# Final combine stage: layer-norm statistics of the expert sum moved from VectorE to ScalarE

A Trainium2 kernel in raw Bass, reviewed for correctness before it was run.

## The reference

~~~python
import math
import jax
import jax.numpy as jnp
from jax import lax
import numpy as np
D_MODEL = 1024
BATCH = 1
SEQ = 1024
DEPTH = 2
DEC_BATCH = 8
DEC_SEQ = 1
PAST_LEN = 2048
PAGE_SIZE = 128
D_A = D_MODEL // 2
HEAD_A = 64
H_A = D_A // HEAD_A
W_LORA = 32
A_LORA = 64
G_LORA = 96
RWKV_COLS = 3 * D_A + W_LORA + A_LORA + G_LORA
D_B = D_MODEL - D_A
HEAD_B = 64
H_B = D_B // HEAD_B
KV_HEADS = 2
Q_PER_KV = H_B // KV_HEADS
SWA_COLS = D_B + 2 * KV_HEADS * HEAD_B
PROJ_COLS = RWKV_COLS + SWA_COLS
WINDOW = 128
N_BUCKETS = 32
MAX_EXACT = 16
REL_MAX_DIST = 128
POOL_WINDOWS = (2, 4, 8, 16)
N_POOL_GROUPS = len(POOL_WINDOWS)
POOL_GROUP = D_MODEL // N_POOL_GROUPS
POOL_KEEP = max(POOL_WINDOWS) - 1
N_EXPERTS = 16
N_GROUPS = 4
EXPERTS_PER_GROUP = N_EXPERTS // N_GROUPS
TOP_K = 2
D_FF = 256
N_EVEN = (DEPTH + 1) // 2
N_ODD = DEPTH // 2
ALPHA = (2.0 * DEPTH) ** 0.25
BETA = (8.0 * DEPTH) ** -0.25
LN_EPS = 1e-5
LNX_EPS = 64e-5
NEG_INF = -1e30
kernel_name = 'hybrid_rwkv7_swa_pool_moe_step'
def layer_norm(x, g, b, eps=LN_EPS):
    xf = x.astype(jnp.float32)
    mu = xf.mean(-1, keepdims=True)
    var = jnp.square(xf - mu).mean(-1, keepdims=True)
    return ((xf - mu) * lax.rsqrt(var + eps) * g + b).astype(x.dtype)
def wkv7_scan(r, decay, k, v, a, b, S0):
    xs = tuple(jnp.moveaxis(t, 1, 0) for t in (r, decay, k, v, a, b))
    def step(S, inp):
        r_t, w_t, k_t, v_t, a_t, b_t = inp
        sa = jnp.einsum('bhij,bhj->bhi', S, a_t)
        S = S * w_t[:, :, None, :] + sa[..., None] * b_t[:, :, None, :] + v_t[..., None] * k_t[:, :, None, :]
        return S, jnp.einsum('bhij,bhj->bhi', S, r_t)
    S, ys = lax.scan(step, S0, xs)
    return jnp.moveaxis(ys, 0, 1), S
def rwkv7_mixer(m, S0, w0, w_w2, a0, w_a2, w_g2, k_k, k_a, r_k, lnx_g, lnx_b):
    Bn, T, _ = m.shape
    m = m.astype(jnp.float32)
    r, k, v, wd, ad, gd = jnp.split(m, [D_A, 2 * D_A, 3 * D_A, 3 * D_A + W_LORA, 3 * D_A + W_LORA + A_LORA], axis=-1)
    w_log = -jax.nn.softplus(-(w0 + jnp.tanh(wd) @ w_w2)) - 0.5
    decay = jnp.exp(-jnp.exp(w_log))
    a = jax.nn.sigmoid(a0 + ad @ w_a2)
    g = jax.nn.sigmoid(gd) @ w_g2
    heads = lambda t: t.reshape(Bn, T, H_A, HEAD_A)
    kk = heads(k * k_k)
    kk = kk / jnp.maximum(jnp.linalg.norm(kk, axis=-1, keepdims=True), 1e-12)
    k = k * (1.0 + (a - 1.0) * k_a)
    r, k, v, a, decay = heads(r), heads(k), heads(v), heads(a), heads(decay)
    y, S = wkv7_scan(r, decay, k, v, -kk, kk * a, S0.astype(jnp.float32))
    mu = y.mean(-1, keepdims=True)
    var = jnp.square(y - mu).mean(-1, keepdims=True)
    y = ((y - mu) * lax.rsqrt(var + LNX_EPS)).reshape(Bn, T, D_A) * lnx_g + lnx_b
    bonus = jnp.sum(r * k * r_k, axis=-1, keepdims=True) * v
    return (y + bonus.reshape(Bn, T, D_A)) * g, S
def t5_bucket(dist):
    n = jnp.maximum(dist, 0)
    scaled = jnp.log(jnp.maximum(n, MAX_EXACT).astype(jnp.float32) / MAX_EXACT) / math.log(REL_MAX_DIST / MAX_EXACT)
    large = jnp.minimum(MAX_EXACT + (scaled * (N_BUCKETS - MAX_EXACT)).astype(jnp.int32), N_BUCKETS - 1)
    return jnp.where(n < MAX_EXACT, n, large)
def window_attention(qb, kb, vb, q_pos, k_pos, sinks, rel_bias):
    s = jnp.einsum('bnqhgd,bnkhd->bnhgqk', qb, kb).astype(jnp.float32) * (HEAD_B ** -0.5)
    dist = q_pos[:, :, None] - k_pos[:, None, :]
    valid = (dist >= 0) & (dist <= WINDOW) & (k_pos[:, None, :] >= 0)
    nb, nq, nk = dist.shape
    bias = jnp.moveaxis(rel_bias.astype(jnp.float32)[t5_bucket(dist)], -1, 1).reshape(nb, KV_HEADS, Q_PER_KV, nq, nk)
    s = jnp.where(valid[None, :, None, None], s + bias[None], NEG_INF)
    sink = sinks.astype(jnp.float32).reshape(1, 1, KV_HEADS, Q_PER_KV, 1)
    m = jnp.maximum(s.max(-1), sink)
    p = jnp.exp(s - m[..., None])
    p = p / (p.sum(-1) + jnp.exp(sink - m))[..., None]
    return jnp.einsum('bnhgqk,bnkhd->bnqhgd', p, vb.astype(jnp.float32))
def swa_mixer(q, k, v, k_buf, v_buf, start_pos, sinks, rel_bias):
    Bn, T, _ = q.shape
    q = q.reshape(Bn, T, KV_HEADS, Q_PER_KV, HEAD_B)
    k = k.reshape(Bn, T, KV_HEADS, HEAD_B)
    v = v.reshape(Bn, T, KV_HEADS, HEAD_B)
    if k_buf is None:
        nb = T // WINDOW
        def band(t):
            cur = t.reshape(Bn, nb, WINDOW, KV_HEADS, HEAD_B)
            prev = jnp.concatenate([jnp.zeros_like(cur[:, :1]), cur[:, :-1]], axis=1)
            return jnp.concatenate([prev, cur], axis=2)
        qb = q.reshape(Bn, nb, WINDOW, KV_HEADS, Q_PER_KV, HEAD_B)
        kb, vb = band(k), band(v)
        q_pos = start_pos + jnp.arange(T).reshape(nb, WINDOW)
        k_pos = jnp.concatenate([q_pos - WINDOW, q_pos], axis=1)
        k_all, v_all = k, v
    else:
        w_buf = k_buf.shape[1]
        k_all = jnp.concatenate([k_buf.astype(k.dtype), k], axis=1)
        v_all = jnp.concatenate([v_buf.astype(v.dtype), v], axis=1)
        qb, kb, vb = q[:, None], k_all[:, None], v_all[:, None]
        q_pos = (start_pos + jnp.arange(T))[None]
        k_pos = (start_pos - w_buf + jnp.arange(w_buf + T))[None]
    o = window_attention(qb, kb, vb, q_pos, k_pos, sinks, rel_bias)
    return o.reshape(Bn, T, D_B), k_all[:, -WINDOW:], v_all[:, -WINDOW:]
def even_mixer(x, prev_row, S0, k_buf, v_buf, start_pos, prm, i):
    w_in = prm['w_in'][i]
    proj = x @ w_in
    pr = proj[..., :RWKV_COLS]
    prev = (prev_row.astype(x.dtype) @ w_in[:, :RWKV_COLS])[:, None]
    shifted = jnp.concatenate([prev, pr[:, :-1]], axis=1)
    mixed = pr + prm['tshift_mu'][i] * (shifted - pr)
    y_a, S = rwkv7_mixer(mixed, S0, prm['decay_w0'][i], prm['decay_w2'][i], prm['iclr_a0'][i], prm['iclr_a2'][i],
                         prm['gate_w2'][i], prm['k_k'][i], prm['k_a'][i], prm['r_k'][i], prm['lnx_g'][i], prm['lnx_b'][i])
    q, ks, vs = jnp.split(proj[..., RWKV_COLS:], [D_B, D_B + KV_HEADS * HEAD_B], axis=-1)
    y_b, k_new, v_new = swa_mixer(q, ks, vs, k_buf, v_buf, start_pos, prm['attn_sinks'][i], prm['rel_bias'])
    out = jnp.concatenate([y_a.astype(x.dtype), y_b.astype(x.dtype)], axis=-1) @ prm['w_out'][i]
    return out, x[:, -1], S, k_new, v_new
def pool_mixer(x, buf, start_pos, w_pool, pool_scale):
    Bn, T, D = x.shape
    xcat = x if buf is None else jnp.concatenate([buf.astype(x.dtype), x], axis=1)
    L = xcat.shape[1]
    base = start_pos - (L - T)
    cs = jnp.concatenate([jnp.zeros((Bn, 1, D), jnp.float32), jnp.cumsum(xcat.astype(jnp.float32), axis=1)], axis=1)
    t = jnp.arange(L - T, L)
    pos = base + t
    hi = cs[:, L - T + 1:]
    means = []
    for gi, w in enumerate(POOL_WINDOWS):
        cols = slice(gi * POOL_GROUP, (gi + 1) * POOL_GROUP)
        lo = jnp.take(cs[..., cols], jnp.maximum(t + 1 - w, 0), axis=1)
        cnt = jnp.minimum(w, pos + 1).astype(jnp.float32)[None, :, None]
        means.append((hi[..., cols] - lo) / cnt)
    pooled = jnp.concatenate(means, axis=-1) - x.astype(jnp.float32)
    mixed = jnp.einsum('btgc,gcd->btgd', pooled.reshape(Bn, T, N_POOL_GROUPS, POOL_GROUP),
                       w_pool.astype(jnp.float32)).reshape(Bn, T, D)
    return (mixed * pool_scale).astype(x.dtype), xcat[:, -POOL_KEEP:]
def moe_ffn(x, w_router, b_router, w_gate, w_up, w_down):
    Bn, T, D = x.shape
    xt = x.reshape(Bn * T, D)
    probs = jax.nn.softmax((xt @ w_router).astype(jnp.float32) + b_router, axis=-1)
    group_score = lax.top_k(probs.reshape(-1, N_GROUPS, EXPERTS_PER_GROUP), TOP_K)[0].sum(-1)
    best_group = jnp.argmax(group_score, axis=-1)
    in_group = (jnp.arange(N_EXPERTS) // EXPERTS_PER_GROUP)[None, :] == best_group[:, None]
    vals, idx = lax.top_k(jnp.where(in_group, probs, -1.0), TOP_K)
    gates = vals / vals.sum(-1, keepdims=True)
    dense_gate = jnp.sum(jax.nn.one_hot(idx, N_EXPERTS, dtype=jnp.float32) * gates[..., None], axis=1)
    y = jnp.zeros(xt.shape, jnp.float32)
    for e in range(N_EXPERTS):
        h = jax.nn.silu(xt @ w_gate[e]) * (xt @ w_up[e])
        y = y + dense_gate[:, e:e + 1] * (h @ w_down[e]).astype(jnp.float32)
    return y.astype(x.dtype).reshape(Bn, T, D)
def trunk(x, start_pos, st_rwkv, st_shift, c_k, c_v, st_pool, prm):
    Bn = x.shape[0]
    fresh = st_rwkv is None
    new_S, new_shift, new_k, new_v, new_pool = [], [], [], [], []
    for layer in range(DEPTH):
        i = layer // 2
        if layer % 2 == 0:
            S0 = jnp.zeros((Bn, H_A, HEAD_A, HEAD_A), jnp.float32) if fresh else st_rwkv[i]
            prev = jnp.zeros((Bn, D_MODEL), x.dtype) if fresh else st_shift[i]
            kb = None if fresh else c_k[i]
            vb = None if fresh else c_v[i]
            h, last, S, kn, vn = even_mixer(x, prev, S0, kb, vb, start_pos, prm, i)
            new_S.append(S)
            new_shift.append(last)
            new_k.append(kn)
            new_v.append(vn)
        else:
            h, pn = pool_mixer(x, None if fresh else st_pool[i], start_pos, prm['w_pool'][i], prm['pool_scale'][i])
            new_pool.append(pn)
        x = layer_norm(ALPHA * x + h, prm['ln_mix_g'][layer], prm['ln_mix_b'][layer])
        f = moe_ffn(x, prm['w_router'], prm['b_router'], prm['w_ex_gate'][layer], prm['w_ex_up'][layer], prm['w_ex_down'][layer])
        x = layer_norm(ALPHA * x + f, prm['ln_ffn_g'][layer], prm['ln_ffn_b'][layer])
    return x, jnp.stack(new_S), jnp.stack(new_shift), jnp.stack(new_k), jnp.stack(new_v), jnp.stack(new_pool)
def setup_inputs(seed: int = 0) -> dict:
    key = jax.random.key(seed)
    k = jax.random.split(key, 33)
    f32 = jnp.float32
    nrm = lambda kk, shape, s=1.0: s * jax.random.normal(kk, shape, f32)
    win_buf = min(WINDOW, PAST_LEN)
    head_profile = jnp.linspace(-6.0, 0.0, HEAD_A, dtype=f32)
    return {
        'x_prompt': nrm(k[0], (BATCH, SEQ, D_MODEL)),
        'x_sample': nrm(k[1], (DEC_BATCH, DEC_SEQ, D_MODEL)),
        'state_rwkv': nrm(k[2], (N_EVEN, DEC_BATCH, H_A, HEAD_A, HEAD_A), 0.3),
        'state_shift': nrm(k[3], (N_EVEN, DEC_BATCH, D_MODEL)),
        'cache_swa_k': nrm(k[4], (N_EVEN, DEC_BATCH, win_buf, KV_HEADS, HEAD_B)),
        'cache_swa_v': nrm(k[5], (N_EVEN, DEC_BATCH, win_buf, KV_HEADS, HEAD_B)),
        'state_pool': nrm(k[6], (N_ODD, DEC_BATCH, POOL_KEEP, D_MODEL)),
        'w_in': nrm(k[7], (N_EVEN, D_MODEL, PROJ_COLS), D_MODEL ** -0.5),
        'tshift_mu': jax.random.uniform(k[8], (N_EVEN, RWKV_COLS), f32),
        'decay_w0': jnp.tile(head_profile, (N_EVEN, H_A)) + nrm(k[9], (N_EVEN, D_A), 0.1),
        'decay_w2': nrm(k[10], (N_EVEN, W_LORA, D_A), 0.1),
        'iclr_a0': nrm(k[11], (N_EVEN, D_A), 0.2),
        'iclr_a2': nrm(k[12], (N_EVEN, A_LORA, D_A), A_LORA ** -0.5),
        'gate_w2': nrm(k[13], (N_EVEN, G_LORA, D_A), G_LORA ** -0.5),
        'k_k': 0.85 + nrm(k[14], (N_EVEN, D_A), 0.05),
        'k_a': 1.0 + nrm(k[15], (N_EVEN, D_A), 0.05),
        'r_k': nrm(k[16], (N_EVEN, H_A, HEAD_A), 0.1),
        'lnx_g': 1.0 + nrm(k[17], (N_EVEN, D_A), 0.1),
        'lnx_b': nrm(k[18], (N_EVEN, D_A), 0.1),
        'attn_sinks': nrm(k[19], (N_EVEN, H_B), 0.5),
        'rel_bias': nrm(k[20], (N_BUCKETS, H_B), 0.5),
        'w_out': nrm(k[21], (N_EVEN, D_MODEL, D_MODEL), D_MODEL ** -0.5 * BETA),
        'w_pool': nrm(k[22], (N_ODD, N_POOL_GROUPS, POOL_GROUP, POOL_GROUP), POOL_GROUP ** -0.5 * BETA),
        'pool_scale': 1.0 + nrm(k[23], (N_ODD, D_MODEL), 0.1),
        'ln_mix_g': 1.0 + nrm(k[24], (DEPTH, D_MODEL), 0.1),
        'ln_mix_b': nrm(k[25], (DEPTH, D_MODEL), 0.1),
        'ln_ffn_g': 1.0 + nrm(k[26], (DEPTH, D_MODEL), 0.1),
        'ln_ffn_b': nrm(k[27], (DEPTH, D_MODEL), 0.1),
        'w_router': nrm(k[28], (D_MODEL, N_EXPERTS), D_MODEL ** -0.5),
        'b_router': nrm(k[29], (N_EXPERTS,), 0.01),
        'w_ex_gate': nrm(k[30], (DEPTH, N_EXPERTS, D_MODEL, D_FF), D_MODEL ** -0.5),
        'w_ex_up': nrm(k[31], (DEPTH, N_EXPERTS, D_MODEL, D_FF), D_MODEL ** -0.5),
        'w_ex_down': nrm(k[32], (DEPTH, N_EXPERTS, D_FF, D_MODEL), D_FF ** -0.5 * BETA),
    }
def reference(x_prompt, x_sample, state_rwkv, state_shift, cache_swa_k, cache_swa_v, state_pool,
              w_in, tshift_mu, decay_w0, decay_w2, iclr_a0, iclr_a2, gate_w2, k_k, k_a, r_k, lnx_g, lnx_b,
              attn_sinks, rel_bias, w_out, w_pool, pool_scale, ln_mix_g, ln_mix_b, ln_ffn_g, ln_ffn_b,
              w_router, b_router, w_ex_gate, w_ex_up, w_ex_down):
    prm = dict(w_in=w_in, tshift_mu=tshift_mu, decay_w0=decay_w0, decay_w2=decay_w2, iclr_a0=iclr_a0,
               iclr_a2=iclr_a2, gate_w2=gate_w2, k_k=k_k, k_a=k_a, r_k=r_k, lnx_g=lnx_g, lnx_b=lnx_b,
               attn_sinks=attn_sinks, rel_bias=rel_bias, w_out=w_out, w_pool=w_pool, pool_scale=pool_scale,
               ln_mix_g=ln_mix_g, ln_mix_b=ln_mix_b, ln_ffn_g=ln_ffn_g, ln_ffn_b=ln_ffn_b,
               w_router=w_router, b_router=b_router, w_ex_gate=w_ex_gate, w_ex_up=w_ex_up, w_ex_down=w_ex_down)
    y_prompt, rwkv_p, shift_p, k_p, v_p, pool_p = trunk(x_prompt, 0, None, None, None, None, None, prm)
    y_sample, rwkv_s, shift_s, k_s, v_s, pool_s = trunk(x_sample, PAST_LEN, state_rwkv, state_shift,
                                                        cache_swa_k, cache_swa_v, state_pool, prm)
    return (y_prompt, y_sample, rwkv_p, rwkv_s, shift_p, shift_s, k_p, k_s, v_p, v_s, pool_p, pool_s)
_drawn_inputs = setup_inputs
def setup_inputs(seed=0):
    import zlib
    import numpy as np
    out = dict(_drawn_inputs(seed))
    spreads = {}
    factors = {'attn_sinks': 8.0}
    for name, (base, spread) in spreads.items():
        noise = np.random.default_rng([zlib.crc32(name.encode()), seed]).standard_normal(out[name].shape)
        drawn = base * np.exp(spread * noise) if base else spread * noise
        out[name] = jnp.asarray(drawn.astype(out[name].dtype))
    for name, factor in factors.items():
        out[name] = (out[name] * factor).astype(out[name].dtype)
    return out
~~~

## The kernel before

This version passed the check below.

Parts that the change does not touch are left out, as marked.

~~~python
from contextlib import ExitStack
import math
import concourse.bass as bass
from concourse import mybir
import numpy as np
F32 = mybir.dt.float32
I32 = mybir.dt.int32
U32 = mybir.dt.uint32
ACT = mybir.ActivationFunctionType
ALU = mybir.AluOpType
AX = mybir.AxisListType.X
P = 128
D = 1024
KD = D // P
T = 1024
NT = T // P
NS = 8
TT = T + NS
TC = TT + NS
PC = TT + 1
S0C = T + 1
DA = 512
HD = 64
HA = DA // HD
WL, AL, GL = 32, 64, 96
KVH = 2
QPK = 4
WIN = 128
NBUCK = 32
NEG = -1e30
POOLW = (2, 4, 8, 16)
KEEP = 15
E = 16
RG, RW = 3, 32
NG = 4
EPG = E // NG
FF = 256
ALPHA = (2.0 * 2) ** 0.25
LN_EPS = 1e-5
LNX_EPS = 64e-5
CH = 64
SC0 = (T // CH) * (CH + 1)
UW = SC0 + NS
DECAY = math.exp(-0.5)
TILES = NT + 1
HALF = P // 2
NBLK = (2 * TT + E * HALF) // P
MOST = -(-TT // HALF)
EARLY = 2
SETS = 4
T_HALVES = NBLK + 1
T_ENDS = 2 * T_HALVES
T_LAST = T_ENDS + E
T_LEN = T_LAST + 1
# ... lines 55 to 65 left out
class Memory:
# ... lines 67 to 76 left out
    def sb(self, name, shape, dt=F32):
        return self.ctx.enter_context(self.nc.sbuf_tensor(f"{self.stage}_{name}", shape, dt))
    def psum(self, name, shape):
        return self.ctx.enter_context(self.nc.psum_tensor(f"{self.stage}_{name}", shape, F32))
    def sem(self, name):
        self.sems.append(self.nc.alloc_semaphore(f"{self.stage}_{name}"))
# ... lines 83 to 87 left out
def project_attend(nc, io, pr, A, B, U, pq, vec, keep, const):
    w_in = io["w_in"][0]
    NR = 3 * DA
    HW = 256
    QC = NR + WL + AL + GL
    H, VW = KVH * QPK, 384
    SC = HD ** -0.5
    R = NS * H
# ... lines 96 to 100 left out
    NW = 3
    Q_SLABS = (1, 2)
    LORA_SLAB = 6
# ... lines 104 to 107 left out
    PLAIN = 6
    LAST = 3 * len(tiles) - 1
    cuts = [(0, 384), (384, 384), (768, 264)]
    V_ROWS = 7
    SCORES, EXPS, TURNED = 16, 18, 21
    S_KEYS, S_SCORES, S_ROWS, S_MAX, S_EXP, S_NORM, S_PROBS, S_OUT, S_TAKEN = (18, 21), (23, 24), 27, 27, 29, 30, 33, (35, 36), 38
    SQUARES, NORMS, LORA, SMALL = 37, 41, 46, 47
    INVERSES = tuple(42 + c if c < 9 else 43 + c for c in range(12))
    SUMS, KEYS = (48, 50, 52, 54), (51, 55, 56, 57)
    WIDE = 48
    H_ACT = 4
    with Memory(nc, "pj") as m:
# ... lines 120 to 192 left out
        def _(sp):
# ... lines 194 to 240 left out
            for h in range(H):
                src = io["bias_scratch"][h, WIN - 1:WIN - 1 + P * (VW - 1)].rearrange("(p x) -> p x", x=VW - 1)[:, 0:2 * WIN]
                sp.dma_start(bias[:, h, :], src).then_inc(q["bias_rd"], 16)
            load_slab(3)
            sp.wait_ge(q["v_tr"], 1)
# ... lines 246 to 465 left out
        def _(act):
# ... lines 467 to 530 left out
            def sample_exps():
                act.wait_ge(q["mx"], 1)
                nc.scalar.activation(sp_[:, :], ss[:, :], ACT.Exp, bias=sst[:, 2:3], accum_out=sst[:, 3:4])
                nc.scalar.activation(sst[:, 4:5], sink[:, :], ACT.Exp, bias=sst[:, 2:3]).then_inc(q["sex"], 1)
            def sample_taken():
                act.wait_ge(q["so"], 2)
# ... lines 537 to 541 left out
            def square(t):
# ... lines 543 to 546 left out
                if t == 3:
                    act.wait_ge(s_bw, 16)
                nc.scalar.activation(A[:, t, :], pr[:, 4 + t, :], ACT.Square, scale=vec["k_k"][:, t:t + 1]).then_inc(s_sq, 1)
            def lora():
                act.wait_ge(s_mix, 3 * (place[12] - PLAIN) + 3)
                nc.scalar.activation(pr[GL:P, 12, :], pr[GL:P, 12, :], ACT.Tanh).then_inc(s_lora, 1)
                nc.scalar.activation(pr[0:GL, 12, :], pr[0:GL, 12, :], ACT.Sigmoid)
            for i, (_, _, mrows, tile) in enumerate(tiles):
                for third, (t0, _, n, _) in enumerate(thirds):
# ... lines 556 to 561 left out
                    else:
                        act.wait_ge(s_mm, at + 1)
                        nc.scalar.activation(pr[0:mrows, tile, t0:t0 + n], product(at)[:, 1:1 + n], ACT.Identity,
                                             scale=omu[0:mrows, tile:tile + 1]).then_inc(s_now, 1)
                    if at == 2:
                        act.wait_ge(s_bp, 1)
# ... lines 568 to 602 left out
        def _(dve):
# ... lines 604 to 619 left out
            def masked_scores(n, half):
# ... lines 621 to 627 left out
                for v in range(KVH):
                    src = pb[:, v, :].rearrange("p (m k) -> p m k", m=2)
                    h0 = 4 * half + v
                    stt(out=s[:, u, h0:h0 + 3:2, lo:], in0=src[:, :, lo:], scalar=SC,
                        in1=bias[:, h0:h0 + 3:2, lo:], op0=ALU.mult, op1=ALU.add).then_inc(q["masked"], 1)
                dve.wait_ge(q["masked"], 4 * n + 2 * half + 2)
                hs = slice(4 * half, 4 * half + 4)
# ... lines 635 to 642 left out
            def normalise(n):
                lo, u = (0 if n else P), n % 2
                dve.wait_ge(q["ex"], n + 1)
                link(tt(st[:, u, 5, :], st[:, u, 2, :], st[:, u, 4, :], ALU.add))
                nc.vector.reciprocal(st[:, u, 5, :], st[:, u, 5, :]).then_inc(q["inv"], 1)
                dve.wait_ge(q["inv"], n + 1)
                tt(s[:, u, 0:H_ACT, lo:], s[:, u, 0:H_ACT, lo:],
# ... lines 650 to 757 left out
def rwkv_chunks(nc, io, pr, A, B, U_, pq, w_swa, s_swa, const):
    HALF = CH // 2
    NLEV = 5
    with Memory(nc, "rc") as m:
# ... lines 762 to 768 left out
        X = m.sb("X", [P, 2, 4, CH])
        XT = m.sb("XT", [P, 2, 4, 2, CH])
        Z = m.sb("Z", [P, 2, 4, 2, HALF])
        RT = m.sb("RBT_RKT", [P, 2, 2, 4, 2, CH])
        MV = m.sb("MV", [P, DA])
        UV = m.sb("U_V", [P, 2, 2, DA])
        MVAS = m.sb("MV_AS", [P, DA])
        ST = m.sb("ST", [P, 2, 4, HD])
        SD = m.sb("ST_decayed", [P, 4, HD])
        HR, HH = HD // 2, HD // 4
        S = pq[:, 4:6, :].rearrange("p t s -> p (t s)")[:, 0:HR * HD].rearrange("p (i j) -> p i j", j=HD)
        W = pr[:, 13, 0:HH * HD].rearrange("p (i j) -> p i j", j=HD)
# ... lines 781 to 790 left out
        names = ("ex ft bke er erc vr vrc ab bka x0 xe0 xe0b lc rr rrc z zc x xe xt xc mv mvc as asc u uc"
                 " sd s sc y yc start so soc out"
                 " pre st rows_tr rows_cp rows_wr rows_rd step0 step1 ys yd ydr ytr").split()
        q = {k: m.sem(k) for k in names}
        block = m.block()
# ... lines 796 to 829 left out
        def _(act):
            def exps(n):
                if n:
                    act.wait_ge(q["ft"], 2 * n)
                nc.scalar.activation(inv[:, :, :].rearrange("p t (h s) -> p t h s", h=2), decays(n, 1), ACT.Exp,
                                     scale=DECAY).then_inc(q["ex"], 1)
                act.wait_ge(q["ex"], 2 * n + 2)
                both = U_[:, :, 2 * (CH + 1) * n:2 * (CH + 1) * (n + 1)]
                nc.scalar.activation(both, both, ACT.Exp, scale=-DECAY).then_inc(q["ex"], 1)
            def take_x(n, lev):
                act.wait_ge(q["xt"], NLEV * n + lev + 1)
# ... lines 841 to 867 left out
            def take_sample_rows(j):
                act.wait_ge(q["rows_tr"], j + 1)
                nc.scalar.copy(vrow[j], pb[0:NS, 2, :]).then_inc(q["rows_cp"], 1)
            nc.scalar.activation(ends[:, :, :], U_[:, :, CH:SC0:CH + 1], ACT.Exp, scale=-DECAY).then_inc(q["ex"], 1)
            exps(0)
            nc.scalar.activation(sample_decay[:, :, :], U_[:, :, SC0:UW], ACT.Exp, scale=-DECAY).then_inc(q["pre"], 1)
            for n in range(NT):
                take_x(n, 0)
# ... lines 876 to 1346 left out
class PoolMixInputs:
    def __init__(self, nc, io, m, late):
        self.sem = m.sem("pool_mix_inputs")
        self.g_ffn, self.b_ffn, self.g_mix, self.b_mix = [late[:, i, :] for i in range(4)]
        self.w, self.scale = m.sb("w_pool", [P, KD, 256]), m.sb("pool_scale", [P, D])
        self.wr = m.sb("w_router", [P, KD, RW])
        self.hist = m.sb("history", [NS * KEEP, D])
# ... lines 1354 to 1357 left out
        self.loads = [(self.g_ffn, row("ln_ffn_g", 0)), (self.b_ffn, row("ln_ffn_b", 0)),
                      (self.g_mix, row("ln_mix_g", 1)), (self.b_mix, row("ln_mix_b", 1)),
                      (self.scale[:, :], io["pool_scale"].to_broadcast([P, D])),
                      (self.wr[:, :, 0:E], io["w_router"].rearrange("(k p) e -> p k e", p=P)),
                      (self.wr[:, :, E:RW], io["w_router"].rearrange("(k p) e -> p k e", p=P)),
# ... lines 1363 to 1368 left out
def combine_pool_mix(nc, io, xr, gates, slots, lg, pm, s_stored, const):
    ORDER = [NT] + list(range(NT))
    with Memory(nc, "cm") as m:
# ... lines 1372 to 1375 left out
        stb = m.sb("stats_b", [P, 2, 18])
        eps = m.sb("eps", [P, 1])
        alpha_i = m.sb("alpha_ident", [P, P])
        part = m.sb("logit_parts", [RG * RW, P])
        sel = m.sb("group_sums", [RG * RW, E])
        pb = m.psum("pb", [P, 8, 512])
        LN = "res st var root rs g x".split()
        qa = {k: m.sem(f"a_{k}") for k in LN}
        qb = {k: m.sem(f"b_{k}") for k in LN}
        q = {k: m.sem(k) for k in "eps alpha sel first wscaled band feats tr cp rp rpc rl ev zero keep".split()}
        s_r = [m.sem(f"rows{i}") for i in range(TILES)]
        block = m.block()
        steps = range(-1, TILES + 4)
        def x_(j):
            return xr[0:rows(ORDER[j]), ORDER[j], :]
        def live(j):
            return 0 <= j < TILES
        @block.gpsimd
        def _(pool):
            nc.gpsimd.memset(eps[:, :], LN_EPS).then_inc(q["eps"], 1)
            nc.gpsimd.memset(lg[:, NT, :], 0.0).then_inc(q["zero"], 1)
            def gather(j):
# ... lines 1398 to 1407 left out
        def _(sp):
# ... lines 1409 to 1413 left out
            for j in range(TILES):
                sp.wait_ge(qb["x"], j + 1)
                sp.dma_start(io["x_stored"][P * ORDER[j]:P * ORDER[j] + rows(ORDER[j]), :], x_(j)).then_inc(s_stored, 16)
            sp.wait_ge(q["keep"], 48)
        @block.tensor
        def _(pe):
# ... lines 1420 to 1438 left out
            def products(j):
# ... lines 1440 to 1447 left out
                for gi in range(4):
                    at = pb[0:n, 2 + gi // 2, 256 * (gi % 2):256 * (gi % 2) + 256]
                    mm(at, alpha_i[0:n, 0:n], x_(j)[:, 256 * gi:256 * gi + 256], start=True, stop=False)
                    for k in range(2):
                        last = mm(at, feats[:, j % 2, 2 * gi + k, 0:n], pm.w[:, 2 * gi + k, :], start=False, stop=(k == 1))
                last.then_inc(qb["res"], 1)
            def transposes(j):
                i = ORDER[j]
# ... lines 1456 to 1488 left out
        def _(act):
            act.wait_ge(q["eps"], 1)
            def first_gate(j):
                i = ORDER[j]
                n = rows(i)
                act.wait_ge(s_r[i], 32)
                nc.scalar.activation(r[0:n, i, 0, :], r[0:n, i, 0, :], ACT.Identity,
                                     scale=gates[0:n, i, 0:1]).then_inc(q["first"], 1)
            def copy_x(j):
                n = rows(ORDER[j])
# ... lines 1499 to 1503 left out
            def copy_feats(j):
                n = rows(ORDER[j])
                act.wait_ge(q["band"], j + 1)
                if j >= 2:
                    act.wait_ge(qb["res"], j - 1)
                nc.scalar.copy(feats[:, j % 2, :, 0:n], pb[:, 0:2, :].rearrange("p b (k t) -> p (b k) t", k=4)[:, :, 0:n])\
                    .then_inc(q["feats"], 1)
# ... lines 1511 to 1517 left out
            for s in steps:
                if live(s - 3):
                    copy_x(s - 3)
                if live(s - 2):
                    norm_root(nc, act, qb, s - 2, rows(ORDER[s - 2]), stb, eps)
                if live(s):
                    copy_feats(s)
                if live(s - 3):
                    copy_parts(s - 3)
                if live(s + 1):
                    norm_root(nc, act, qa, s + 1, rows(ORDER[s + 1]), sta, eps)
                if live(s + 2):
                    first_gate(s + 2)
        @block.vector
        def _(dve):
            stt = nc.vector.scalar_tensor_tensor
            dve.wait_ge(pm.sem, pm.all)
            nc.vector.tensor_tensor(pm.w[:, :, :].rearrange("p (g k) n -> p g k n", g=4),
                                    pm.w[:, :, :].rearrange("p (g k) n -> p g k n", g=4),
                                    pm.scale[:, :].rearrange("p (g n) -> p g n", g=4).unsqueeze(2).to_broadcast([P, 4, 2, 256]),
                                    ALU.mult).then_inc(q["wscaled"], 1)
            dve.wait_ge(q["zero"], 1)
            def gather_residual(j):
# ... lines 1541 to 1543 left out
                dve.wait_ge(q["first"], j + 1)
                stt(out=x_(j), in0=r2, scalar=gates[0:n, i, 1:2], in1=r1, op0=ALU.mult, op1=ALU.add).then_inc(qa["res"], 1)
            def mixed(j):
                return pb[0:rows(ORDER[j]), 2:4, :].rearrange("p b n -> p (b n)")
# ... lines 1548 to 1551 left out
            for s in steps:
                if live(s - 2):
                    norm_stats(nc, dve, qb, s - 2, mixed(s - 2), stb)
                    if s - 2 == 0:
                        dve.wait_ge(q["keep"], 32)
                    elif s - 2 == TILES - 1:
                        dve.wait_ge(q["keep"], 48)
                    norm_centre(nc, dve, qb, s - 2, x_(s - 2), mixed(s - 2), stb, pm.g_mix)
                if live(s + 1):
                    gather_residual(s + 1)
                    norm_stats(nc, dve, qa, s + 1, x_(s + 1), sta)
                    norm_centre(nc, dve, qa, s + 1, x_(s + 1), x_(s + 1), sta, pm.g_ffn)
                if live(s - 4):
                    take_logits(s - 4)
                if live(s - 2):
                    norm_finish(nc, dve, qb, s - 2, x_(s - 2), stb, pm.b_mix)
                if live(s + 1):
                    norm_finish(nc, dve, qa, s + 1, x_(s + 1), sta, pm.b_ffn)
def norm_stats(nc, dve, q, j, src, st):
    n, s = src.shape[0], st[:, j % 2, :]
    dve.wait_ge(q["res"], j + 1)
    for h in range(2):
        last = nc.vector.bn_stats(s[0:n, 6 * h:6 * h + 6], src[:, 512 * h:512 * h + 512])
    last.then_inc(q["st"], 1)
    dve.wait_ge(q["st"], j + 1)
    nc.vector.bn_aggr(s[0:n, 12:14], s[0:n, 0:12]).then_inc(q["var"], 1)
def norm_centre(nc, dve, q, j, x, src, st, g):
    n, s = x.shape[0], st[:, j % 2, :]
    dve.wait_ge(q["var"], j + 1)
    nc.vector.scalar_tensor_tensor(out=x, in0=src, scalar=s[0:n, 12:13], in1=g[0:n, :],
                                   op0=ALU.subtract, op1=ALU.mult).then_inc(q["g"], 1)
def norm_root(nc, act, q, j, n, st, eps):
    s = st[:, j % 2, :]
    act.wait_ge(q["var"], j + 1)
    nc.scalar.activation(s[0:n, 14:15], s[0:n, 13:14], ACT.Sqrt, bias=eps[0:n, :]).then_inc(q["root"], 1)
def norm_finish(nc, dve, q, j, x, st, b):
    n, s = x.shape[0], st[:, j % 2, :]
    dve.wait_ge(q["root"], j + 1)
    nc.vector.reciprocal(s[0:n, 15:16], s[0:n, 14:15]).then_inc(q["rs"], 1)
    dve.wait_ge(q["rs"], j + 1)
    dve.wait_ge(q["g"], j + 1)
    nc.vector.scalar_tensor_tensor(out=x, in0=x, scalar=s[0:n, 15:16], in1=b[0:n, :],
                                   op0=ALU.mult, op1=ALU.add).then_inc(q["x"], 1)
def mix_out(nc, io, pr, ya, pq, vec, w_swa, s_swa, xr, lg, s_stored, tables, const):
    LAG = 2
    SWA, RWKV = (4, 5, 6, 7), (0, 1, 2, 3)
    with Memory(nc, "mo0") as m:
# ... lines 1599 to 1606 left out
        xT = m.sb("xT", [P, KD, P])
        sq = m.sb("squares", [P, 4, P])
        bb = m.sb("bonus", [P, 2, 4, P])
        gate = m.sb("gate", [P, 4, P])
        st = m.sb("stats", [P, 2, 18])
        pick = m.sb("samples_of_groups", [P, NS])
        groups = xin[:, 1, :]
        eps = m.sb("eps", [P, 1])
        pb = m.psum("pb", [P, 8, 512])
        q = {k: m.sem(k) for k in ("in g2 w_rwkv0 w_rwkv1 mm res st var root rs g x tr cp sel rp rpc rl ev eps zero"
                                   " mu d sq vy sd rkk rk bo bv gt gc chain rd yd pick cg cgc").split()}
        s_x = [m.sem(f"x{i}") for i in range(2)]
        block = m.block()
        def x_(i):
            return xr[0:rows(i), i, :]
        def of_tile(a, j):
# ... lines 1623 to 1628 left out
        def _(sp):
# ... lines 1630 to 1634 left out
            for i in range(TILES):
                if i >= 2:
                    sp.wait_ge(q["res"], i - 1)
                src = io["x_prompt"][0, P * i:P * i + P, :] if i < NT else io["x_sample"][:, 0, :]
                sp.dma_start(xin[0:rows(i), i % 2, :], src).then_inc(s_x[i % 2], 16)
            for dst, src in tables.loads:
                sp.dma_start(dst, src).then_inc(tables.sem, 16)
            for i in range(TILES):
                sp.wait_ge(q["x"], i + 1)
                sp.dma_start(io["x_stored"][P * i:P * i + rows(i), :], x_(i)).then_inc(s_stored, 16)
        @block.gpsimd
        def _(pool):
            def products_of_r_k(j):
# ... lines 1648 to 1653 left out
                nc.gpsimd.tensor_tensor(bb[:, j % 2, :, 0:n], bb[:, j % 2, :, 0:n],
                                        vec["r_k"][:, :].unsqueeze(2).to_broadcast([P, 4, n]), ALU.mult).then_inc(q["rkk"], 1)
            nc.gpsimd.memset(const["lnx_eps"][:, :], LNX_EPS).then_inc(q["eps"], 1)
            nc.gpsimd.memset(eps[:, :], LN_EPS).then_inc(q["eps"], 1)
            pool.dma_start(g[:, :], io["ln_mix_g"][0:1, :].to_broadcast([P, D])).then_inc(q["in"], 16)
            pool.dma_start(b[:, :], io["ln_mix_b"][0:1, :].to_broadcast([P, D])).then_inc(q["in"], 16)
# ... lines 1660 to 1676 left out
        def _(pe):
# ... lines 1678 to 1698 left out
            def products(i, ks):
                n = rows(i)
                for k in ks:
                    if k == SWA[0]:
                        if i == 0:
                            pe.wait_ge(s_swa, 32)
                        if i >= 2:
                            pe.wait_ge(q["res"], i - 1)
                    if k == RWKV[0]:
                        pe.wait_ge(q["yd"], i + 1)
# ... lines 1709 to 1718 left out
            def sample_products():
                pe.wait_ge(q["res"], NT - 1)
                pe.wait_ge(q["yd"], TILES)
                for j, k in enumerate(SWA + RWKV):
# ... lines 1723 to 1802 left out
        def _(act):
            act.wait_ge(q["eps"], 2)
            def square(j):
                n = rows(j)
                act.wait_ge(q["d"], j + 1)
                if j:
                    act.wait_ge(q["rd"], j)
                nc.scalar.activation(sq[:, :, 0:n], of_tile(ya, j), ACT.Square).then_inc(q["sq"], 1)
            def deviations(j):
                act.wait_ge(q["vy"], j + 1)
                nc.scalar.activation(sq[:, :, 0:rows(j)], bank(j), ACT.Sqrt, scale=1.0 / HD, bias=const["lnx_eps"][:, :])\
                    .then_inc(q["sd"], 1)
            def copy_gates(j):
# ... lines 1816 to 1835 left out
            for i in range(TILES + LAG):
# ... lines 1837 to 1840 left out
                if 1 <= i <= TILES:
                    norm_root(nc, act, q, i - 1, rows(i - 1), st, eps)
                if i + 1 < TILES:
                    deviations(i + 1)
                    copy_gates(i + 1)
                if i == NT:
                    act.wait_ge(q["cg"], 1)
                    act.wait_ge(q["res"], NT)
                    nc.scalar.copy(groups, pb[:, 0:2, :].rearrange("p b n -> p (b n)")).then_inc(q["cgc"], 1)
                if i >= LAG:
                    copy_parts(i - LAG)
        @block.vector
        def _(dve):
# ... lines 1854 to 1862 left out
            def scale_y(j):
                n, y = rows(j), of_tile(ya, j)
                dve.wait_ge(q["sd"], j + 1)
                link(nc.vector.reciprocal(sq[:, :, 0:n], sq[:, :, 0:n]))
                tt(y, y, sq[:, :, 0:n], ALU.mult).then_inc(q["rd"], 1)
                dve.wait_ge(q["rd"], j + 1)
# ... lines 1869 to 1882 left out
            for i in range(TILES + LAG + 1):
# ... lines 1884 to 1887 left out
                if 1 <= i <= TILES:
# ... lines 1889 to 1895 left out
                    banks = pb[0:n, 2 * (j % 2):2 * (j % 2) + 2, :].rearrange("p b n -> p (b n)")
                    stt(out=x_(j), in0=xin[0:n, j % 2, :], scalar=ALPHA, in1=banks, op0=ALU.mult, op1=ALU.add).then_inc(q["res"], 1)
                    norm_stats(nc, dve, q, j, x_(j), st)
                if i + 1 < TILES:
                    bonus_of_v(i + 1)
                if 1 <= i <= TILES:
                    norm_centre(nc, dve, q, j, x_(j), x_(j), st, g)
                    norm_finish(nc, dve, q, j, x_(j), st, b)
                if i + 1 < TILES:
                    scale_y(i + 1)
class RouteTables:
    WIDTHS = {"valid": TILES, "token": 2 * TILES, "rank_e": E, "rank_g": NG, "block_first": RW, "lane": P,
# ... lines 1908 to 1925 left out
def experts(nc, io, layer, xr, lg, gates, slots, table, weights, tables, stored, const, ahead, s_ahead):
    with Memory(nc, f"ex{layer}") as m:
# ... lines 1928 to 1931 left out
        A = m.sb("assigned", [P, TILES, E])
# ... lines 1933 to 1958 left out
        pb = m.psum("pb", [P, 8, 512])
        r = {k: m.sem(f"route_{k}") for k in "mx ex as rk chain lanes blocks sum parts part tokens token_list now tokens_set tab".split()}
        q = {k: m.sem(k) for k in "gu xt halves_plus_1 ht silu h xca xcv hc alpha_x y b_read b_gate_up b_down loaded stored".split()}
        s_xs = [m.sem(f"x_rows{u}") for u in range(2)]
        s_st = m.sem("y_rows_stored")
# ... lines 1964 to 2013 left out
        def _(pool):
# ... lines 2015 to 2026 left out
            ident = const["ident"]
            nc.gpsimd.tensor_tensor(group_sum[:, :], ident[0:RG * RW, 0:RW], ident[0:RG * RW, RW:2 * RW], ALU.add).then_inc(r["sum"], 1)
            pool.wait_ge(r["sum"], 1)
            nc.gpsimd.tensor_tensor(group_sum[:, :], group_sum[:, :], ident[0:RG * RW, 2 * RW:3 * RW], ALU.add).then_inc(r["sum"], 1)
            pool.wait_ge(r["token_list"], 1)
            pool.wait_ge(s_stored, n_stored)
# ... lines 2033 to 2043 left out
        def _(pe):
# ... lines 2045 to 2104 left out
            last.then_inc(r["parts"], 1)
            pe.wait_ge(r["sum"], 2)
            pe.wait_ge(r["part"], 1)
            mm(pb[:, 4, 0:NBLK], part, group_sum[:, 0:NBLK], start=True, stop=True).then_inc(r["tokens"], 1)
# ... lines 2109 to 2120 left out
        def _(act):
# ... lines 2122 to 2131 left out
            def body(i, u, first):
# ... lines 2133 to 2136 left out
                if not first:
                    act.wait_ge(q["y"], j - 1)
                nc.scalar.activation(ax[:, u, :], xs[:, u, :], ACT.Identity, scale=ALPHA).then_inc(q["alpha_x"], 1)
                act.wait_ge(q["gu"], j + 1)
                if not first:
# ... lines 2142 to 2165 left out
        def _(dve):
# ... lines 2167 to 2205 left out
            link(tt(t9[:, 3, :], t9[:, 1, :], t9[:, 2, :], ALU.add))
            link(nc.vector.reciprocal(t9[:, 3, :], t9[:, 3, :]))
            for c in range(2):
                last = tt(gates[:, :, c], t9[:, 1 + c, :], t9[:, 3, :], ALU.mult)
# ... lines 2210 to 2213 left out
            tt(slot[:, :, :], upto[:, :, :].rearrange("p e t -> p t e"),
               pb[:, 6, 0:TILES * E].rearrange("p (t e) -> p t e", t=TILES), ALU.add)
            total = upto[:, :, TILES - 1]
            M3 = [P, MOST, E]
            over = cmpb[:, 0:MOST, :]
            link(ts(nb[:, 1, :], total, 1.0, 1.0 / HALF, ALU.max, ALU.mult))
            link(tt(over, nb[:, 1, :].unsqueeze(1).to_broadcast(M3), t["lane"][:, 0:MOST].unsqueeze(2).to_broadcast(M3), ALU.is_gt))
            link(red(nb[:, 0, :], over.rearrange("p t e -> p e t"), AX, ALU.add))
# ... lines 2222 to 2258 left out
            link(ts(tf[:, T_LAST:T_LAST + 1], tf[:, T_LAST:T_LAST + 1], -1.0, None, ALU.add))
            nc.vector.tensor_copy(table[:, :], tf[0:1, :]).then_inc(r["tab"], 1)
            dve.wait_ge(r["tab"], 1)
            def out(i, u, first):
                j = 2 * i + u
                dve.wait_ge(q["halves_plus_1"], 2 * j + 3)
                dve.wait_ge(q["alpha_x"], j + 1)
                if not (first and u == 0):
                    dve.wait_ge(s_st, 16 * j)
                nc.vector.tensor_tensor(y[:, :], ax[:, u, :], pb[:, 5:7, :].rearrange("p b n -> p (b n)"), ALU.add)\
                    .then_inc(q["y"], 1)
            def second_half(j, expert, part):
                src = wgu[:, bass.ds(expert % SETS, 1), 4 * part:4 * part + 4, :].rearrange("p c k n -> p (c k n)")
                nc.vector.tensor_copy(half_wgu[:, 4 * part:4 * part + 4, :].rearrange("p k n -> p (k n)"), src)\
                    .then_inc(q["b_gate_up"], 1)
            def body(i, u, first):
                j = 2 * i + u
                expert = entry(dve, T_HALVES + j + 1, 0, E - 1)
                dve.wait_ge(q["loaded"], expert + 1)
                dve.wait_ge(q["b_read"], j + 1)
                second_half(j + 1, expert, 0)
                dve.wait_ge(q["silu"], j + 1)
                nc.vector.tensor_tensor(h[:, u, :], h[:, u, :], pb[:, 2 + u, FF:2 * FF], ALU.mult).then_inc(q["h"], 1)
                copy_x(dve, nc.vector.tensor_copy, 1, "xcv", j + 1)
                dve.wait_ge(q["gu"], j + 1)
                second_half(j + 1, expert, 1)
                if not (first and u == 0):
                    out(i - 1 + u, 1 - u, first)
            copy_x(dve, nc.vector.tensor_copy, 1, "xcv", 0)
            expert = entry(dve, T_HALVES, 0, E - 1)
            dve.wait_ge(s_stored, n_stored)
            dve.wait_ge(q["loaded"], expert + 1)
            second_half(0, expert, 1)
            final = steps(dve, body)
            dve.wait_ge(q["halves_plus_1"], 2 * final + 3)
            dve.wait_ge(s_last, 16)
            dve.wait_ge(s_st, 16 * final)
            nc.vector.scalar_tensor_tensor(out=y[:, :], in0=x_last, scalar=ALPHA,
                                           in1=pb[:, 5:7, :].rearrange("p b n -> p (b n)"), op0=ALU.mult, op1=ALU.add)\
                .then_inc(q["y"], 1)
def combine(nc, io, xr, gates, slots, ln, const):
    g, b, s_ln = ln
    with Memory(nc, "cb1") as m:
        r = m.sb("expert_rows", [P, TILES, 2, D])
        diag = m.sb("gate_diagonals", [P, 2, 2, P])
        st = m.sb("stats", [P, 2, 18])
        eps = m.sb("eps", [P, 1])
        pb = m.psum("pb", [P, 8, 512])
        q = {k: m.sem(k) for k in "eps diag res st var root rs g x out".split()}
        s_r = [m.sem(f"rows{i}") for i in range(TILES)]
        block = m.block()
        def x_(i):
            return xr[0:rows(i), i, :]
        def summed(i):
            return pb[0:rows(i), 2 * (i % 4):2 * (i % 4) + 2, :].rearrange("p b n -> p (b n)")
        @block.gpsimd
        def _(pool):
            nc.gpsimd.memset(eps[:, :], LN_EPS).then_inc(q["eps"], 1)
            for i in range(TILES):
                n = rows(i)
                for c in range(2):
                    pool.indirect_dma_start(r[0:n, i, c, :], None, io["slots_out"],
                                            bass.IndirectOffsetOnAxis(ap=slots[0:n, i, c:c + 1], axis=0))\
                        .then_inc(s_r[i], 16)
        @block.sync
        def _(sp):
            for i in range(TILES):
                sp.wait_ge(q["x"], i + 1)
                dst = io["o_y_prompt"][0, P * i:P * i + P, :] if i < NT else io["o_y_sample"][:, 0, :]
                sp.dma_start(dst, x_(i)).then_inc(q["out"], 16)
            sp.wait_ge(q["out"], 16 * TILES)
        @block.tensor
        def _(pe):
            for i in range(TILES):
                n = rows(i)
                if i >= 4:
                    pe.wait_ge(q["g"], i - 3)
                out = pb[:, 2 * (i % 4):2 * (i % 4) + 2, :]
                pe.wait_ge(q["diag"], 2 * i + 2)
                pe.wait_ge(s_r[i], 32)
                for h in range(2):
                    half = slice(512 * h, 512 * h + 512)
                    for c in range(2):
                        last = nc.tensor.matmul(out[0:n, h, :], diag[0:n, i % 2, c, 0:n], r[0:n, i, c, half],
                                                start=(c == 0), stop=(c == 1))
                last.then_inc(q["res"], 1)
        @block.scalar
        def _(act):
            def diagonals(i):
                n = rows(i)
                if i >= 2:
                    act.wait_ge(q["res"], i - 1)
                for c in range(2):
                    nc.scalar.activation(diag[0:n, i % 2, c, :], const["ident"][0:n, :], ACT.Identity,
                                         scale=gates[0:n, i, c:c + 1]).then_inc(q["diag"], 1)
            for i in range(2):
                diagonals(i)
            act.wait_ge(q["eps"], 1)
            for i in range(TILES):
                norm_root(nc, act, q, i, rows(i), st, eps)
                if i + 2 < TILES:
                    diagonals(i + 2)
        @block.vector
        def _(dve):
            dve.wait_ge(s_ln, 32)
            for i in range(TILES):
                norm_stats(nc, dve, q, i, summed(i), st)
                norm_centre(nc, dve, q, i, x_(i), summed(i), st, g)
                norm_finish(nc, dve, q, i, x_(i), st, b)
def constants():
    i = np.arange(P)
    tabs = {"ident": np.eye(P), "head_ones": (i[:, None] // HD) == (i[None, :] // HD),
            "not_earlier": -1.0 * (i[:, None] >= i[None, :]), "ones": np.ones((P, P))}
    c = np.arange(CH)
    chunk = {"low": c[:, None] > c[None, :], "up": c[:, None] < c[None, :],
             "up_incl": c[:, None] <= c[None, :], "eye": np.eye(CH)}
    for lev in range(6):
        b = 1 << lev
        off = ((c[:, None] // (2 * b)) == (c[None, :] // (2 * b))) & ((c[:, None] // b) % 2 == 1) & ((c[None, :] // b) % 2 == 0)
        chunk[f"lev{lev}T"] = off.T if lev == 0 else off.T[:, (c // b) % 2 == 1]
    tabs.update({k: np.concatenate([v, v]) for k, v in chunk.items()})
    tabs.update({k: np.kron(np.eye(2), chunk[k]) for k in LEVELS})
    tabs["first"] = np.block([[chunk["lev0T"], chunk["up"]], [chunk["up"], chunk["lev0T"]]])
    dist = 2 * WIN - 1 - np.arange(384)
    n = np.maximum(dist, 0)
    scaled = np.log(np.maximum(n, 16).astype(np.float32) / np.float32(16)) / np.float32(math.log(128 / 16))
    large = np.minimum(16 + (scaled * np.float32(16)).astype(np.int32), NBUCK - 1)
    bucket = np.where(n < 16, n, large)
    valid = (dist >= 0) & (dist <= WIN)
    onehot = np.zeros((NBUCK + 1, 384))
    onehot[np.where(valid, bucket, NBUCK), np.arange(384)] = 1
    r = np.arange(NS * 8)
    own = np.where((r[:, None] // 8) == np.arange(NS)[None, :], 0.0, NEG)
    w = np.array(POOLW)[None, :, None]
    inside = (i[:, None, None] <= i[None, None, :]) & (i[:, None, None] > i[None, None, :] - w)
    now = np.eye(P)[:, None, :]
    band = inside / w - now
    first = inside / np.minimum(w, i[None, None, :] + 1) - now
    before = (i[:, None, None] - P > np.arange(16)[None, None, :] - w) / w
    hr = np.arange(NS * KEEP)
    of_hist = ((hr[:, None, None] // KEEP) == np.arange(NS)[None, None, :]) & (hr[:, None, None] % KEEP >= KEEP + 1 - w)
    flat = lambda a: a.reshape(a.shape[0], -1)
    tok = i[:, None] + P * np.arange(TILES)[None, :]
    out = {**{k: v for k, v in tabs.items()}, "onehot": onehot, "neg": np.full((1, 8), NEG), "own": own,
           "rowhead": np.tile(np.eye(8), (NS, 1)),
           "band": flat(band), "band_first": flat(first), "band_before": flat(before), "band_history": flat(of_hist / w),
           "band_own": flat(np.eye(NS)[:, None, :] * (1.0 / w - 1.0)),
           "valid": tok < TT, "token": np.concatenate([tok, tok], axis=1),
           "rank_e": np.tile(E - np.arange(E)[None, :], (P, 1)), "rank_g": np.tile(NG - np.arange(NG)[None, :], (P, 1)),
           "block_first": np.tile(P * np.arange(RW)[None, :], (P, 1)), "lane": np.tile(i[None, :], (P, 1)),
           "scan_on": np.tile((np.arange(TILES) > 0)[None, :], (P, E)), "one": np.ones((P, E))}
    return {f"c_{k}": np.ascontiguousarray(np.asarray(v).astype(np.float32)) for k, v in out.items()}
SQUARE = ("head_ones",)
CHUNK = ("low", "up_incl", "eye")
LEVELS = ("lev1T", "lev2T", "lev3T", "lev4T", "lev5T")
_INS = ['x_prompt', 'x_sample', 'state_rwkv', 'state_shift', 'cache_swa_k', 'cache_swa_v', 'state_pool', 'w_in',
# ... lines 2415 to 2417 left out
_OUTS = [('y_prompt', (1, T, D)), ('y_sample', (NS, 1, D)), ('rwkv_prompt', (1, 1, HA, HD, HD)),
# ... lines 2419 to 2422 left out
def build(nc, io):
    with ExitStack() as whole:
        sb = lambda ctx, name, shape, dt=F32: ctx.enter_context(nc.sbuf_tensor(name, shape, dt))
# ... lines 2426 to 2434 left out
        with ExitStack() as layer0:
# ... lines 2436 to 2454 left out
            with ExitStack() as rwkv:
                pr = sb(rwkv, "mixed", [P, 14, TT])
                with ExitStack() as recurrence:
                    B = sb(recurrence, "kk_rate", [P, 4, TT])
                    U = sb(recurrence, "decay_sums", [P, 4, UW])
                    project_attend(nc, io, pr, ya, B, U, pq, vec, loads, const)
                    late = whole.enter_context(nc.sbuf_tensor("late_rows", [P, 4, D], F32, side="right"))
                    rwkv_chunks(nc, io, pr, ya, B, U, pq, late, s_swa, const)
                xr = whole.enter_context(nc.sbuf_tensor("x_rows", [P, TILES, D], F32, side="right"))
# ... lines 2464 to 2477 left out
def declare(nc, inputs):
    arrays, io = {}, {}
    for name in _INS:
        a = np.ascontiguousarray(inputs[name])
        arrays[f"in_{name}"] = a
        io[name] = nc.dram_tensor(f"in_{name}", a.shape, F32, kind="ExternalInput").ap()
    for name, a in constants().items():
        arrays[f"in_{name}"] = a
        io[name] = nc.dram_tensor(f"in_{name}", a.shape, F32, kind="ExternalInput").ap()
    for name, shape in _OUTS:
        io["o_" + name] = nc.dram_tensor(f"out_{name}", shape, F32, kind="ExternalOutput").ap()
    for name, shape in (("bias_scratch", (8, P * 384)), ("sample_scratch", (6, NS, DA)), ("sample_y", (NS, DA)),
                        ("x_stored", (TT, D)), ("slots_out", (NBLK * P, D))):
        io[name] = nc.dram_tensor(f"scratch_{name}", shape, F32, kind="Internal").ap()
# ... lines 2492 to 2501 left out
~~~

## The change

The last combine sums each token's two gated expert rows in PSUM and layer-norms the result. This version takes the statistics off VectorE. ScalarE forms the sum with an accumulating Identity pass, turns it into minus the mean, and forms the sum of squared deviations with an accumulating Square pass whose bias is that value. VectorE keeps only the centring, the reciprocal and the final scale and shift. It starts centring as soon as the mean is known, while ScalarE is still on the second moment.

~~~diff
--- before.py
+++ after.py
@@ -2300,12 +2300,13 @@
     g, b, s_ln = ln
     with Memory(nc, "cb1") as m:
         r = m.sb("expert_rows", [P, TILES, 2, D])
         diag = m.sb("gate_diagonals", [P, 2, 2, P])
-        st = m.sb("stats", [P, 2, 18])
+        moments = m.sb("moments", [P, 2, 5])
+        seen = m.sb("passed_over", [P, D])
         eps = m.sb("eps", [P, 1])
         pb = m.psum("pb", [P, 8, 512])
-        q = {k: m.sem(k) for k in "eps diag res st var root rs g x out".split()}
+        q = {k: m.sem(k) for k in "eps diag res sum mean squares root rs g x out".split()}
         s_r = [m.sem(f"rows{i}") for i in range(TILES)]
         block = m.block()
         def x_(i):
             return xr[0:rows(i), i, :]
@@ -2332,8 +2333,9 @@
             for i in range(TILES):
                 n = rows(i)
                 if i >= 4:
                     pe.wait_ge(q["g"], i - 3)
+                    pe.wait_ge(q["squares"], i - 3)
                 out = pb[:, 2 * (i % 4):2 * (i % 4) + 2, :]
                 pe.wait_ge(q["diag"], 2 * i + 2)
                 pe.wait_ge(s_r[i], 32)
                 for h in range(2):
@@ -2350,22 +2352,45 @@
                     act.wait_ge(q["res"], i - 1)
                 for c in range(2):
                     nc.scalar.activation(diag[0:n, i % 2, c, :], const["ident"][0:n, :], ACT.Identity,
                                          scale=gates[0:n, i, c:c + 1]).then_inc(q["diag"], 1)
+            def moments_of(i):
+                n = rows(i)
+                total, minus_mean, squares, root = (moments[0:n, i % 2, k:k + 1] for k in range(4))
+                act.wait_ge(q["res"], i + 1)
+                nc.scalar.activation(seen[0:n, :], summed(i), ACT.Identity, accum_out=total).then_inc(q["sum"], 1)
+                act.wait_ge(q["sum"], i + 1)
+                if i >= 2:
+                    act.wait_ge(q["g"], i - 1)
+                nc.scalar.activation(minus_mean, total, ACT.Identity, scale=-1.0 / D).then_inc(q["mean"], 1)
+                act.wait_ge(q["mean"], i + 1)
+                nc.scalar.activation(seen[0:n, :], summed(i), ACT.Square, bias=minus_mean, accum_out=squares)\
+                    .then_inc(q["squares"], 1)
+                act.wait_ge(q["squares"], i + 1)
+                if i >= 2:
+                    act.wait_ge(q["rs"], i - 1)
+                nc.scalar.activation(root, squares, ACT.Sqrt, bias=eps[0:n, :], scale=1.0 / D).then_inc(q["root"], 1)
             for i in range(2):
                 diagonals(i)
             act.wait_ge(q["eps"], 1)
             for i in range(TILES):
-                norm_root(nc, act, q, i, rows(i), st, eps)
+                moments_of(i)
                 if i + 2 < TILES:
                     diagonals(i + 2)
         @block.vector
         def _(dve):
             dve.wait_ge(s_ln, 32)
             for i in range(TILES):
-                norm_stats(nc, dve, q, i, summed(i), st)
-                norm_centre(nc, dve, q, i, x_(i), summed(i), st, g)
-                norm_finish(nc, dve, q, i, x_(i), st, b)
+                n = rows(i)
+                dve.wait_ge(q["mean"], i + 1)
+                nc.vector.scalar_tensor_tensor(out=x_(i), in0=summed(i), scalar=moments[0:n, i % 2, 1:2], in1=g[0:n, :],
+                                               op0=ALU.add, op1=ALU.mult).then_inc(q["g"], 1)
+                dve.wait_ge(q["root"], i + 1)
+                nc.vector.reciprocal(moments[0:n, i % 2, 4:5], moments[0:n, i % 2, 3:4]).then_inc(q["rs"], 1)
+                dve.wait_ge(q["rs"], i + 1)
+                dve.wait_ge(q["g"], i + 1)
+                nc.vector.scalar_tensor_tensor(out=x_(i), in0=x_(i), scalar=moments[0:n, i % 2, 4:5], in1=b[0:n, :],
+                                               op0=ALU.mult, op1=ALU.add).then_inc(q["x"], 1)
 def constants():
     i = np.arange(P)
     tabs = {"ident": np.eye(P), "head_ones": (i[:, None] // HD) == (i[None, :] // HD),
             "not_earlier": -1.0 * (i[:, None] >= i[None, :]), "ones": np.ones((P, P))}
~~~

## The check

The check is the build for the chip, then a run in the instruction-level simulator with its race detector on. The run must end, and the outputs must be finite and agree with the reference within bounds. The ways it can end:

A. it passes
B. a data race: two accesses to the same memory (SBUF, PSUM or DRAM) that nothing orders, a PSUM bank conflict among them
C. a semaphore race: a wait that different increments can meet, or an increment or clear that is not ordered with a wait and can change what the wait sees
D. deadlock or hang: instructions wait on each other for ever, whether the build finds the cycle, the simulator stops, or the run times out
E. NaN or inf turns up in an output or on the way
F. wrong values: finite, but they differ from the reference by more than the check allows
G. a read of memory that was never written or still holds another tile's data, or an access out of bounds
H. the build refuses the kernel: no space, an operand or instruction that the hardware rules do not allow, or a check of the builder such as low-precision accumulation
I. the chip stops the program with an error

## The review, before the run

**PSUM banks (least trusted).** Tile `i` lives in banks `2*(i%4)` and `2*(i%4)+1`, as returned by `summed(i)`.
- PE writes them. Before reuse PE waits `q["g"] >= i-3` and the new `q["squares"] >= i-3`. Both mean tile `i-4` is finished, so PE against each reader is ordered.
- ScalarE reads them twice, in the Identity pass and in the Square pass. VectorE reads them once, in the stt that increments `q["g"]`.
- The Identity pass comes before VectorE's read, through `q["sum"]`, `q["mean"]` and `dve.wait_ge(q["mean"], i + 1)`.
- The Square pass has no such edge. ScalarE issues it after `act.wait_ge(q["mean"], i + 1)`, and the same increment releases VectorE's stt.
- ScalarE does wait on `g`, but `act.wait_ge(q["g"], i - 1)` covers tile `i-2` only. VectorE never waits on `squares`; its wait on `root` comes after the centring.

Both engines therefore stream 1024 fp32 from the same two banks and the same partitions `0:n`, starting from one semaphore event. Each pass takes around a microsecond, so they overlap from tile 0 onward.

Neither access is a write, so no bytes race in the ordinary sense. The Trainium skill's PSUM page, however, says ScalarE and VectorE touching one bank and quadrant at once is a collision, read against read included. It reports wrong data as well as the error.

The old code had no second reader: bn_stats and centring both ran on VectorE. Elsewhere in the visible code, readers are ordered by data or split by bank. In the expert stage, for example, VectorE waits on `silu` before reading bank `2 + u`. Nothing shown proves that same-bank reads from two engines are accepted.

**`moments` slots, two deep.**
- `total` is read by the mean op of tile `i-2`, which ScalarE has waited on.
- `minus_mean` is rewritten after `g >= i-1`, so VectorE's use in tile `i-2` is done. ScalarE's own use is covered by its earlier `squares` wait.
- `squares` is last read by Sqrt of tile `i-2`. That read precedes the `sum` increment of `i-1` on the same in-order engine, and ScalarE has waited on that increment.
- `root` is rewritten after `rs >= i-1`. Safe.
- Column 4 is last read by the final stt of `i-2`. VectorE then waits on `rs` of `i-1`, which is later in its own order. Safe.

**`seen`.** It is a write-only dump. Identity, Square and the next Identity are separated by the `sum` and `squares` waits. Safe.

**Counts and deadlock.** `sum`, `mean`, `squares`, `root`, `rs`, `g` and `x` each rise by one per tile from one engine over nine tiles. ScalarE runs diagonals 0 and 1, then moments 0, diagonals 2, moments 1, and so on. `moments_of(i)` needs `res` of `i`, whose diagonals are already made and whose banks were freed by tile `i-4`. Its waits on VectorE concern `i-2`, whose mean and root already exist. There is no cycle.

**Values.** Square receives `x - mean`. Sqrt receives `squares/1024 + eps`. The centring adds minus the mean and multiplies by `g`. This matches the reference in fp32. `accum_out` is already used in `sample_exps`. The sample tile uses rows `0:8` throughout, and nothing unwritten is read.

**Space and legality.** `seen` adds 4 KiB per partition and the statistics shrink slightly. `expert_rows` takes 72 KiB. `combine_pool_mix` uses the same gather shape plus pool weights, features and history, so the extra should fit. The `[n,1]` bias and scalar operands are fp32, and the centring stt has only one PSUM input.

**Closing.** Every suspicion closes on a line except the shared read of `summed(i)`. A centring wait on `squares` instead of `mean` would order it. The pass case rests on the detector ignoring read-against-read bank conflicts.

A 0.27, B 0.64, C 0.01, D 0.01, E 0.01, F 0.02, G 0.01, H 0.02, I 0.01.

Forecast: B.

## The result

The version failed with a data race.

~~~text
PsumBankConflict: PSUM bank conflict (core 0): Activation READ(cb1_pb) and the earlier DVE READ(cb1_pb) both use PSUM bank 0, partitions 0-31, and nothing orders them: the earlier instruction is DVE instruction #1043 and engine Activation is only synchronized with DVE instructions through #1042. Two engines may not access one 2048-byte PSUM bank within the same 32-partition quadrant at the same time, reads included and whether or not their bytes overlap (here partitions 0-127 on DVE and 0-127 on Activation): the bank is one single-ported RAM per partition and the hardware does not arbitrate. On trn2 the NEFF runs to completion and NRT reports TRAINIUM_NC_ERROR_TYPE_PSUM_COLLISION (NRT_EXEC_COMPLETED_WITH_ERR, code 1004), a colliding read can return corrupted data and a colliding Activation or DVE write is mostly dropped; measured for every pairing of a PE write, an Activation read or write and a DVE read or write in one block, clean across quadrants and across banks. Order the two with a semaphore wait, or put them on different banks. (neuron-cc's scheduler fences such pairs, in a pass concourse does not run; Tile serializes the accesses to each PSUM bank.)
Prior Instruction I-14723 : DVE TensorScalarPtr wait:S[cb1_mean]>=1 out=[dt.float32@x_rows_set:[[9216, 128], [1, 1024]]] in=[dt.float32@cb1_pb_set:[[4096, 128], [1, 1024]], dt.float32@cb1_moments_set+1:[[10, 128], [1, 1]], dt.float32@late_rows_set:[[4096, 128], [1, 1024]]] op0=AluOpType.add reverse0=False op1=AluOpType.mult reverse1=False apply_transpose=False is_tensor_scalar_addr=False is_scalar_tensor_tensor=True is_tensor_tensor_scan=False negate_second_output=False  update:S[cb1_g]++1
Current Instruction I-14617 : ACT Activation wait:S[cb1_mean]>=1 out=[dt.float32@cb1_passed_over_set:[[1024, 128], [1, 1024]], dt.float32@cb1_moments_set+2:[[10, 128], [1, 1]]] in=[dt.float32@cb1_pb_set:[[4096, 128], [1, 1024]], dt.float32@cb1_moments_set+1:[[10, 128], [1, 1]], 1, 0] func=ActivationFunctionType.Square  update:S[cb1_squares]++1
~~~

## The repair

A later version passed the same check. Against the failing version:

~~~diff
--- before.py
+++ after.py
@@ -2375,19 +2375,19 @@
             for i in range(TILES):
                 moments_of(i)
                 if i + 2 < TILES:
                     diagonals(i + 2)
         @block.vector
         def _(dve):
             dve.wait_ge(s_ln, 32)
             for i in range(TILES):
                 n = rows(i)
-                dve.wait_ge(q["mean"], i + 1)
+                dve.wait_ge(q["squares"], i + 1)
                 nc.vector.scalar_tensor_tensor(out=x_(i), in0=summed(i), scalar=moments[0:n, i % 2, 1:2], in1=g[0:n, :],
                                                op0=ALU.add, op1=ALU.mult).then_inc(q["g"], 1)
                 dve.wait_ge(q["root"], i + 1)
                 nc.vector.reciprocal(moments[0:n, i % 2, 4:5], moments[0:n, i % 2, 3:4]).then_inc(q["rs"], 1)
                 dve.wait_ge(q["rs"], i + 1)
                 dve.wait_ge(q["g"], i + 1)
                 nc.vector.scalar_tensor_tensor(out=x_(i), in0=x_(i), scalar=moments[0:n, i % 2, 4:5], in1=b[0:n, :],
                                                op0=ALU.mult, op1=ALU.add).then_inc(q["x"], 1)
 def constants():
~~~

## Why

**The fault.** In `moments_of(i)` ScalarE raises `q["mean"]` when minus the mean is ready. That one increment releases two readers of `summed(i)`:

- ScalarE passes `act.wait_ge(q["mean"], i + 1)` and issues the Square pass over `summed(i)`.
- VectorE passes `dve.wait_ge(q["mean"], i + 1)` and issues the centring `scalar_tensor_tensor` with `in0=summed(i)`.

Neither waits for the other. VectorE next waits on `root`, which is after its PSUM read. ScalarE's waits on VectorE are `act.wait_ge(q["g"], i - 1)` and `act.wait_ge(q["rs"], i - 1)`. Both are guarded by `if i >= 2` and reach only tile `i-2`.

**How the message arises.** Both printed instructions carry `wait:S[cb1_mean]>=1`. The wait value is `i + 1`, so this is trip 0. There `summed(0)` is banks 0 and 1 and `rows(0)` is 128, which matches "bank 0" and "partitions 0-127" on both sides.

The prior instruction updates `cb1_g`, so it is the centring. The current one has `func=ActivationFunctionType.Square` and updates `cb1_squares`. ScalarE is synchronized with DVE only through #1042, and the centring is #1043. In trip 0 the `i >= 2` waits are skipped, so nothing in `moments_of` orders ScalarE after the centring.

By the code the same pair is unordered in every later trip too. The message shown is from the first.

**The repair.** One line changes: `dve.wait_ge(q["mean"], i + 1)` becomes `dve.wait_ge(q["squares"], i + 1)`. `squares` rises when the Square pass completes, so ScalarE's last read of these banks comes before the centring.

- The Identity pass is covered as well, since Square follows it through `sum` and `mean`.
- The value of `minus_mean` is still ordered, because Square itself waited on `mean`.
- ScalarE's next pass over the same banks is for tile `i+4`. It waits on `res`, and PE raises that only after `pe.wait_ge(q["g"], i - 3)` for that tile, so the reverse direction is closed.
- The Sqrt that follows reads only SBUF and may overlap the centring.

This cures the fault. The two reads become truly sequential and the check is not bypassed. The price is the overlap of the centring with the second moment.

**Lines not involved.** PE's added `pe.wait_ge(q["squares"], i - 3)` orders PE against the Square read and does nothing between the two readers. After the repair `g` already implies `squares`, so that wait looks redundant; removing it is not run. The `moments` slots, `seen`, the Sqrt scale and the reciprocal are unchanged between the failing and the passing version.

**Not settled.** The tool reports missing order. It does not measure how long the two reads overlapped or what values they would have returned. No timing is shown, so whether the repaired split is still faster than the original is open.

## On a chip

Yes, by the Trainium skill's PSUM page: ScalarE reading and VectorE reading one bank and quadrant together raised `PSUM_COLLISION` on 20 of 20 executes in the measured campaign, and colliding readers mostly got wrong data. Here both 1024-element passes start from the same semaphore increment, so an overlap is very likely, and the centred values or the sum of squares could be corrupted while the run ends with status 1004. That rests on the skill page and the code; no chip run of this kernel is shown.

## The review in hindsight

The review was right on the letter, the pair of instructions and the cure. The deciding step was to list all three readers of `summed(i)` and ask for an edge between each pair: "The Square pass has no such edge. ScalarE issues it after `act.wait_ge(q["mean"], i + 1)`, and the same increment releases VectorE's stt."

It then checked that ScalarE's wait on `g` reaches only tile `i-2` and that VectorE never waits on `squares`. It did not stop at "Neither access is a write" but applied the bank rule for reads against reads. Its proposed order, "A centring wait on `squares` instead of `mean`", is the repair that passed.

The places it closed as safe (`moments`, `seen`, counts, space, numerics) are consistent with the later version, which changes only the one wait and passes.

## What to carry to other kernels

When work on a PSUM tile is split between ScalarE and VectorE, list every instruction of both that touches each bank, reads included, and find the wait that orders each pair. Two readers on different engines that are released by the same semaphore increment, with no other wait ordering them, can run at the same time, and in one bank and quadrant that is a conflict even though no byte is written. A wait that protects the bank against PE's next write need not order the readers of one tile among themselves.
